# Transformer layer: modulated feed-forwards around an attention and recurrent mixer

A Trainium2 kernel in raw Bass, and a series of changes to it. Each change is traced through the code, then its result is given.

The kernel runs one layer with channels on partitions and 512 tokens along the free axis: a feed-forward, a mixer and a second feed-forward, each with a norm and with shift, scale and gate columns from nine modulation blocks. Weights stream in units into two `raw` slots; the scalar engine rounds each unit into `whi`, the vector engine (GpSimd for the first two units) writes the remainder to `wlo`, and the tensor engine issues three matmuls per 128-wide block into PSUM. Modulation blocks 0 and 1 are accumulated by `ada_add` into `fin`, summed over partitions by `mod_sum` and given their bias by `mod_bias`. Blocks 2 to 8 are row products with `csr`, which `ada_row` reduces into `modt` within the steps of the first feed-forward. Each engine has its own instruction stream, and counting semaphores such as `unit_used`, `ada_added`, `mod_summed` and `mod_ready` order the streams and the dependent instructions within one stream.

## The inputs

The reference program's inputs, by name, type and shape:

~~~text
x: float32 [1, 512, 1024]
c: float32 [1, 1024]
w_ada: float32 [1, 1024, 9216]
b_ada: float32 [1, 9216]
ffn1_norm: float32 [1, 1024]
ffn1_w1: float32 [1, 1024, 2816]
ffn1_w3: float32 [1, 1024, 2816]
ffn1_w2: float32 [1, 2816, 1024]
mix_norm: float32 [1, 1024]
w_in: float32 [1, 1024, 3584]
hg_lb_fwd: float32 [2, 512]
hg_lb_bwd: float32 [2, 512]
hg_out_norm: float32 [1, 128]
rg_conv_w: float32 [1, 4, 512]
rg_conv_b: float32 [1, 512]
rg_wa_fwd: float32 [1, 8, 64, 64]
rg_ba_fwd: float32 [1, 512]
rg_wx_fwd: float32 [1, 8, 64, 64]
rg_bx_fwd: float32 [1, 512]
rg_lam_fwd: float32 [1, 512]
rg_wa_bwd: float32 [1, 8, 64, 64]
rg_ba_bwd: float32 [1, 512]
rg_wx_bwd: float32 [1, 8, 64, 64]
rg_bx_bwd: float32 [1, 512]
rg_lam_bwd: float32 [1, 512]
w_out: float32 [1, 1024, 1024]
ffn2_norm: float32 [1, 1024]
ffn2_w1: float32 [1, 1024, 2816]
ffn2_w3: float32 [1, 1024, 2816]
ffn2_w2: float32 [1, 2816, 1024]
final_norm: float32 [1024]
~~~

## The kernel

This version passes the check below. Parts that the changes do not touch are left out, as marked.

~~~python
from contextlib import ExitStack
import numpy as np
import concourse.bass as bass
from concourse import mybir
F32 = mybir.dt.float32
F32R = mybir.dt.float32r
U8 = mybir.dt.uint8
ALU = mybir.AluOpType
ACT = mybir.ActivationFunctionType
P = 128
T = 512
D = 1024
FF = 2816
KD = D // P
KF = FF // P
TC = T // P
HEADS = 4
RT = 4
N_MOD = 9
EPS = 1e-6
UNIT = KD * P
HALF_UNITS = KF // 2
PAIR_UNITS = HALF_UNITS - 4
LEVELS = (64, 32, 16, 8, 4, 2, 1)
U_FFN1 = 0
U_MIX = U_FFN1 + 3 * KF
N_Z = 28
U_OUT = U_MIX + N_Z
U_FFN2 = U_OUT + 8
N_UNITS = U_FFN2 + 3 * KF
Z_UNITS = ([("v", 0), ("v", 1)] + [("rx", i) for i in range(4)] + [("v", 2), ("v", 3)]
# ... lines 32 to 34 left out
EVACS = [sum(w != "v" for w, _ in Z_UNITS[:m + 1]) for m in range(len(Z_UNITS))]
TANH_MIN = -1.0 + 2.0 ** -24
OUT_BLOCKS = ([(k, o) for k in range(6) for o in range(4)] + [(k, o) for k in range(5) for o in (4, 5)]
              + [(k, o) for k in (6, 7) for o in range(4)] + [(k, o) for k in (5, 6, 7) for o in (4, 5)]
              + [(k, o) for o in (6, 7) for k in range(KD)])
Z_COLUMN = {"q": 0, "f": 512, "b": 1024, "v": 1536, "g": 2048, "rx": 2560, "gate": 3072}
MODS = ("sc1", "sh1", "g1", "sh2", "sc2", "g2", "sh3", "sc3", "g3")
MOD_AT = {"sh1": 0, "sc1": 1, "g1": 2, "sh2": 3, "sc2": 4, "g2": 5, "sh3": 6, "sc3": 7, "g3": 8}
VEC = {}
_at = 0
for _name, _n in (("c", 8), ("b_ada", 72), ("norm0", 8), ("norm1", 8), ("norm2", 8), ("norm3", 8),
                  ("lb", 16), ("hg_norm", 1), ("conv_w", 16), ("conv_b", 4), ("ba", 8), ("bx", 8), ("lam", 8)):
    VEC[_name] = _at
    _at += _n
N_VEC = _at
def build(nc, xt, wu, wada, c_rows, vecs_in, bd_in, consts_in, out):
    with ExitStack() as ctx:
        place = [nc.sbuf_base + (-nc.sbuf_base) % 64]
        def at(name, shape, dt, offset):
            n = int(np.prod(shape[1:])) * (1 if dt == U8 else 4)
            return nc.alloc_sbuf_tensor_at(name, shape, dt, offset=offset), offset + (n + 63) // 64 * 64
        def sb(name, shape, dt=F32):
            t, place[0] = at(name, shape, dt, place[0])
            return t
        def sem(name):
            return ctx.enter_context(nc.semaphore(name))
        x = sb("x", [P, KD, T])
        h_at = place[0]
        hhi = sb("hhi", [P, KD, T], F32R)
        hlo = sb("hlo", [P, KD, T], F32R)
        raw = sb("raw", [P, 2, UNIT])
        whi = sb("whi", [P, 2, UNIT], F32R)
        wlo = sb("wlo", [P, 2, UNIT], F32R)
        vecs = sb("vecs", [P, N_VEC])
        ident = sb("ident", [P, P])
        ones = sb("ones", [P, P])
        epst = sb("epst", [P, 1])
        cs = sb("cs", [P, KD])
        mods = sb("mods", [P, N_MOD * KD])
        scale = sb("scale", [P, 3 * KD])
        gates = sb("gates", [P, 3 * KD])
        rms = sb("rms", [P, TC])
        rinv = sb("rinv", [P, TC])
        tmp = sb("tmp", [P, 2, T])
        small = sb("small", [P, 136])
        sp4, nsp4 = small[:, 0:8], small[:, 8:16]
        lbm, omh = small[:, 16:24], small[:, 24:32]
        nomh, omk = small[:, 120:128], small[:, 128:136]
        half_b, half_gain = small[:, 56:72], small[:, 72:73]
        arena = place[0]
        off = arena
        ghi, off = at("ghi", [P, KF, T], F32R, off)
        glo, off = at("glo", [P, KF, T], F32R, off)
        sq, off = at("sq", [P, 4, T], F32, off)
        silu_sb, off = at("silu_sb", [P, T], F32, off)
        g32, off = at("g32", [P, T], F32, off)
        ada, off = at("ada", [P, 4, D], F32, off)
        acc, off = at("acc", [P, D], F32, off)
        csr, _ = at("csr", [P, D], F32, off)
        modt, _ = at("modt", [P, 2 * KD], F32, off + D * 4)
        fin, off = at("fin", [P, D], F32, off)
        outt, _ = at("outt", [P, KD, T], F32, arena)
        yhi, _ = at("yhi", [P, KD, T], F32R, h_at)
        ylo, _ = at("ylo", [P, KD, T], F32R, h_at + KD * T * 4)
        off = arena
        vn, off = at("vn", [P, TC, T], F32, off)
        pt, off = at("pt", [P, TC * TC, P], F32, off)
        w3, off = at("w3", [P, 2, 3, T], F32, off)
        cum, off = at("cum", [P, 2, 2, T], F32, off)
# ... lines 104 to 107 left out
        far, off = at("far", [P, 4, P], F32, off)
        tot, off = at("tot", [P, 2, TC], F32, off)
        etot, off = at("etot", [P, 2, 2, TC], F32, off)
        lgend, off = at("lgend", [P, TC], F32, off)
        masks, off = at("masks", [P, 7, P], U8, off)
        resets, off = at("resets", [P, T], F32, off)
# ... lines 114 to 126 left out
        psum = ctx.enter_context(nc.psum_tensor("psum", [P, 8, T], F32))
        bank = [psum[:, b, :] for b in range(8)]
        modp = psum[:, 5, 0:8]
        def sums(n):
            return bank[(6, 6, 0, 6, 7)[n]][:, 0:TC]
        def rb(n):
            return bank[(7, 7, 1, 7, 7)[n]]
        vecs_loaded, x_loaded, mix_loaded = sem("vecs_loaded"), sem("x_loaded"), sem("mix_loaded")
        ada_first = [sem(f"ada_first{i}") for i in range(4)]
        ada_loaded = [sem(f"ada_loaded{i}") for i in range(4)]
        raw_loaded = [sem(f"raw_loaded{i}") for i in range(2)]
        hi_done, lo_done, unit_used = sem("hi_done"), sem("lo_done"), sem("unit_used")
        ones_set, cs_done, small_done = sem("ones_set"), sem("cs_done"), sem("small_done")
        ada_added, mod_summed, mod_ready = sem("ada_added"), sem("mod_summed"), sem("mod_ready")
        cols_ready = sem("cols_ready")
        c_loaded, csr_done = sem("c_loaded"), sem("csr_done")
        sq_done, sq_added, sq_used = sem("sq_done"), sem("sq_added"), sem("sq_used")
        rms_done, rinv_done = sem("rms_done"), sem("rinv_done")
        rb_done, htmp_done = sem("rb_done"), sem("htmp_done")
        hhi_done, hlo_done = sem("hhi_done"), sem("hlo_done")
        zq_done, gelu_done = sem("zq_done"), sem("gelu_done")
        silu_done, gate_prod, ghi_done, glo_done = sem("silu_done"), sem("gate_prod"), sem("ghi_done"), sem("glo_done")
        x_ready, out_ready, stored = sem("x_ready"), sem("out_ready"), sem("stored")
        masks_set = sem("masks_set")
        v_copied, z_evac, rxp_zero = sem("v_copied"), sem("z_evac"), sem("rxp_zero")
# ... lines 152 to 154 left out
        rg_step, rg_scanned = sem("rg_step"), sem("rg_scanned")
        clamped, k_done, ln_done = sem("clamped"), sem("k_done"), sem("ln_done")
        cum_step, cum_ready, tot_ready, etot_done = sem("cum_step"), sem("cum_ready"), sem("tot_ready"), sem("etot_done")
        dif_done, dec_done, qk_done, far_done = sem("dif_done"), sem("dec_done"), sem("qk_done"), sem("far_done")
        scored, blk_copied, blk_masked = sem("scored"), sem("blk_copied"), sem("blk_masked")
        pv_done, osb_done, osq_done, osum_done = sem("pv_done"), sem("osb_done"), sem("osq_done"), sem("osum_done")
        orms_done, orinv_done, orb_done = sem("orms_done"), sem("orinv_done"), sem("orb_done")
        on_step, on_done, yrg_done, yhi_done, y_ready = (sem("on_step"), sem("on_done"), sem("yrg_done"),
                                                         sem("yhi_done"), sem("y_ready"))
        def vec(name, i=0, n=1):
            return vecs[:, VEC[name] + i:VEC[name] + i + n]
        def mod(name, i=0, n=1):
            m = MODS.index(name) * KD + i
            return mods[:, m:m + n]
        SHIFT = ("sh1", "sh2", "sh3")
        STEPS = 4 + len(LEVELS)
        STEPS_AT = ([[0], [1, 2]] + [[g + 1] for g in range(2, 10)],
                    [[0, 1], [2], [3, 4], [5, 6], [7], [8, 9], [10]])
        QG_COUNT = {z: 1 + sum(w in "qg" for w, _ in Z_UNITS[:m]) for m, z in enumerate(Z_UNITS) if z[0] in "qg"}
        def gate_bank(dr, ct):
            return 6 - 4 * (dr and ct % 2)
        def evac_wait(eng, h, s):
            if s < 4:
                eng.wait_ge(blk_copied, 4 * h + s + 1)
            else:
                eng.wait_ge(blk_masked, (STEPS - 4) * h + s - 3)
        def step_before(h, s, n):
            g = STEPS * h + s - n
            return (g // STEPS, g % STEPS) if g >= 0 else None
        block = ctx.enter_context(nc.Block())
        @block.sync
        def _(sp_):
            sp_.dma_start(vecs[:], vecs_in).then_inc(vecs_loaded, 16)
            sp_.dma_start(ident[:], consts_in[:, 0:P]).then_inc(vecs_loaded, 16)
            for k in range(4):
                sp_.dma_start(ada[:, k, :], wada[k]).then_inc(ada_first[k], 16)
            for i in range(2):
                n = KD // 2
                sp_.dma_start(x[:, n * i:n * i + n, :], xt[T * i:T * i + T].rearrange("(d p) t -> p d t", p=P)
                              ).then_inc(x_loaded, 16)
            for k in range(4, 16):
                sp_.wait_ge(ada_added, k - 3)
                sp_.dma_start(ada[:, k % 4, :], wada[k]).then_inc(ada_first[k % 4], 16)
            for u in range(2):
                sp_.dma_start(raw[:, u, :], wu[u]).then_inc(raw_loaded[u], 16)
            with sp_.Fori(1, N_UNITS // 2) as j:
                for s in range(2):
# ... lines 202 to 209 left out
        def _(pool):
            def add_squares(n, part):
                if part == 0:
                    pool.wait_ge(sq_done, KD * n + 4)
                    nc.gpsimd.tensor_tensor(sq[:, 0:2, :], sq[:, 0:2, :], sq[:, 2:4, :], ALU.add).then_inc(sq_added, 1)
                    pool.wait_ge(sq_added, 4 * n + 1)
                    nc.gpsimd.tensor_tensor(sq[:, 0, :], sq[:, 0, :], sq[:, 1, :], ALU.add).then_inc(sq_added, 1)
                else:
                    pool.wait_ge(sq_done, KD * n + 6)
                    nc.gpsimd.tensor_tensor(sq[:, 0, :], sq[:, 0, :], sq[:, 1, :], ALU.add).then_inc(sq_added, 1)
                    pool.wait_ge(sq_done, KD * n + 7)
                    pool.wait_ge(sq_added, 4 * n + 3)
                    nc.gpsimd.tensor_tensor(sq[:, 0, :], sq[:, 0, :], sq[:, 2, :], ALU.add).then_inc(sq_added, 1)
            add_squares(0, 0)
            add_squares(0, 1)
            for k in range(8):
                pool.wait_ge(ada_added, 13 + k)
                pool.dma_start(ada[:, k % 4, :], wada[16 + k]).then_inc(ada_loaded[k % 4], 16)
                if k == 3:
                    for u in range(2):
                        pool.wait_ge(hi_done, u + 1)
                        nc.gpsimd.tensor_tensor(wlo[:, u, :], raw[:, u, :], whi[:, u, :], ALU.subtract
                                                ).then_inc(lo_done, 1)
                    pool.wait_ge(mod_summed, 2)
                    pool.dma_start(csr[:], c_rows).then_inc(c_loaded, 16)
            with pool.Fori(3, N_MOD) as j:
                for k in range(8):
                    pool.wait_ge(ada_added, 8 * j + (k - 3))
                    pool.dma_start(ada[:, k % 4, :], wada[bass.ds(8 * j + k, 1)].rearrange("a p n -> p (a n)")
                                   ).then_inc(ada_loaded[k % 4], 16)
            add_squares(1, 0)
            add_squares(1, 1)
            pool.wait_ge(unit_used, U_MIX)
            pool.wait_ge(sq_used, 3 * 2)
            pool.dma_start(bd[:], bd_in).then_inc(mix_loaded, 16)
            pool.dma_start(mask_f, consts_in[:, P + T:P + T + 7 * P]).then_inc(mix_loaded, 16)
            pool.dma_start(resets[:], consts_in[:, P:P + T]).then_inc(mix_loaded, 16)
            def square_a(dr, ct):
                gi = RT * dr + ct
                pool.wait_ge(a_done, gi + 1)
                if gi >= 2:
                    pool.wait_ge(one_a2, gi - 1)
                nc.gpsimd.tensor_tensor(a2[:, ct % 2, :], ra[:, ct, :], ra[:, ct, :], ALU.mult).then_inc(a2_done, 1)
            for ct in range(RT):
                square_a(0, ct)
            pool.wait_ge(masks_set, 1)
            for h in range(HEADS):
                p = h % 2
                pool.wait_ge(tot_ready, 2 * (h + 1))
                if h:
                    pool.wait_ge(dec_done, 9 * h)
                nc.gpsimd.tensor_tensor(dif[:, 1].rearrange("p l (c t) -> p l c t", c=TC),
                                        tot[:].unsqueeze(3).broadcast_to([P, 2, TC, P]),
                                        cum[:, p].rearrange("p l (c t) -> p l c t", c=TC),
                                        ALU.subtract).then_inc(dif_done, 1)
                for i, hw in enumerate(LEVELS):
                    e = i + 2
                    if e > 2:
                        pool.wait_ge(dec_done, 9 * h + e - 1)
                    c5 = cum[:, p].rearrange("p l (n two w) -> p l n two w", two=2, w=hw)
                    d5 = dif[:, e % 2].rearrange("p l (n two w) -> p l n two w", two=2, w=hw)
# ... lines 271 to 283 left out
        def _(act):
            def hi(j, slot):
                act.wait_ge(raw_loaded[slot], 16 * (j + 1))
                if not (isinstance(j, int) and j == 0):
                    act.wait_ge(unit_used, 2 * j + (slot - 1))
                nc.scalar.activation(whi[:, slot, :], raw[:, slot, :], ACT.Copy).then_inc(hi_done, 1)
            def hi_u(u):
                if u < N_UNITS:
                    hi(u // 2, u % 2)
            def square(n, d):
                if n == 0:
                    act.wait_ge(x_loaded, 16 * 2)
                else:
                    act.wait_ge(x_ready, KD * (n - 1) + d + 1)
                if d >= 4:
                    act.wait_ge(sq_used, 3 * n + 1)
                elif n:
                    act.wait_ge(sq_used, 3 * n)
                nc.scalar.activation(sq[:, d % 4, :], x[:, d, :], ACT.Square).then_inc(sq_done, 1)
            def root(n):
                act.wait_ge(sq_used, 3 * (n + 1))
                nc.scalar.activation(rms[:], sums(n), ACT.Sqrt, bias=epst[:], scale=1.0 / D).then_inc(rms_done, 1)
            def h_upper(n):
                if n == 0:
                    act.wait_ge(mod_ready, 2)
                for d in range(KD):
                    act.wait_ge(htmp_done, KD * n + d + 1)
                    nc.scalar.activation(hhi[:, d, :], tmp[:, d % 2, :], ACT.Identity,
                                         bias=mod(SHIFT[n], d)).then_inc(hhi_done, 1)
            def up_step(n, f, fp, i):
                j = (U_FFN1, U_FFN2)[n] // 2 + 2 * i + fp
                hi(j + 1, 0)
                act.wait_ge(unit_used, 2 * j + 1)
                if not (isinstance(f, int) and KF * n + f == 0):
                    act.wait_ge(gate_prod, f + KF * n)
                nc.scalar.activation(silu_sb[:], bank[fp], ACT.Silu).then_inc(silu_done, 1)
                if isinstance(f, int) and KF * n + f == 0:
                    act.wait_ge(c_loaded, 16)
                    nc.scalar.activation(csr[:], csr[:], ACT.Silu).then_inc(csr_done, 1)
                hi(j + 1, 1)
                act.wait_ge(gate_prod, f + (KF * n + 1))
                nc.scalar.activation(ghi[:, bass.ds(f, 1), :].rearrange("p a t -> p (a t)"), g32[:],
                                     ACT.Copy).then_inc(ghi_done, 1)
            def ffn_up(n):
                for fp in range(2):
                    up_step(n, fp, fp, 0)
                nc.scalar.preload_act_table(ACT.Silu)
                with act.Fori(1, KF // 2) as i:
                    for fp in range(2):
                        up_step(n, 2 * i + fp, fp, i)
            def ffn_down(n):
                norm = (1, 3)[n]
                u0 = (U_FFN1, U_FFN2)[n] + 2 * KF
                nc.scalar.preload_act_table(ACT.Sqrt)
                for half in range(2):
                    u = u0 + HALF_UNITS * half
                    hi_u(u + 2)
                    if half:
                        for d in range(4):
                            square(norm, d)
                    with act.Fori(0, (PAIR_UNITS if half else HALF_UNITS - 1) // 2) as i:
                        for s in range(2):
                            v = u + 3 + s
                            hi(i + v // 2, v % 2)
                for d in range(4, KD):
                    if d < 7:
                        hi_u(u + PAIR_UNITS + d - 2)
                    square(norm, d)
                root(norm)
                hi_u(u + HALF_UNITS + 1)
            act.wait_ge(vecs_loaded, 32)
            nc.scalar.activation(cs[:], vec("c", 0, 8), ACT.Silu).then_inc(cs_done, 1)
            act.wait_ge(small_done, 1)
            nc.scalar.activation(small[:, 32:40], small[:, 32:40], ACT.Exp).then_inc(cs_done, 1)
# ... lines 358 to 370 left out
            def z_bank(m):
                act.wait_ge(unit_used, U_MIX + m + 1)
                return bank[m % 2]
# ... lines 374 to 422 left out
            def rg_exp(dr, ct):
                gi = RT * dr + ct
                act.wait_ge(tanh_done, gi + 1)
                nc.scalar.activation(ra[:, ct, :], ra[:, ct, :], ACT.Exp, bias=nsp4[:, gi:gi + 1],
                                     scale=nsp4[:, gi:gi + 1]).then_inc(a_done, 1)
            def rg_root(dr):
                for ct in range(RT):
                    act.wait_ge(one_a2, RT * dr + ct + 1)
                    nc.scalar.activation(rt[:, ct, :], rt[:, ct, :], ACT.Sqrt).then_inc(root_done, 1)
# ... lines 432 to 469 left out
            def o_root(h):
                act.wait_ge(osum_done, h + 1)
                nc.scalar.activation(rms[:], sums(4), ACT.Sqrt, bias=epst[:],
                                     scale=1.0 / P).then_inc(orms_done, 1)
            def gelu(k):
                act.wait_ge(z_evac, EVACS[zi[("gate", k)]])
                nc.scalar.activation(gg[:, k, :], gg[:, k, :], ACT.Gelu_apprx_tanh).then_inc(gelu_done, 1)
# ... lines 477 to 563 left out
        def _(dve):
            def lo(j, slot):
                dve.wait_ge(hi_done, 2 * j + (slot + 1))
                nc.vector.tensor_tensor(wlo[:, slot, :], raw[:, slot, :], whi[:, slot, :],
                                        ALU.subtract).then_inc(lo_done, 1)
            def lo_u(u):
                if u < N_UNITS:
                    lo(u // 2, u % 2)
            def ada_add(j, k):
                dve.wait_ge(ada_first[k % 4], 32 * j + 16 * (k // 4 + 1))
                if not (j == 0 and k == 0):
                    dve.wait_ge(ada_added, 8 * j + k)
                dst = acc
                if k == 7:
                    dst = fin
                    if j:
                        dve.wait_ge(mod_summed, j)
                if k == 0:
                    nc.vector.tensor_scalar(dst[:], ada[:, k % 4, :], cs[:, k:k + 1], None,
                                            ALU.mult).then_inc(ada_added, 1)
                else:
                    nc.vector.scalar_tensor_tensor(dst[:], ada[:, k % 4, :], cs[:, k:k + 1], acc[:], ALU.mult,
                                                   ALU.add).then_inc(ada_added, 1)
            def ada_row(j, k):
                dve.wait_ge(ada_loaded[k % 4], 32 * j + (16 * (k // 4 + 1) - 64))
                if isinstance(j, int) and j == 2:
                    dve.wait_ge(csr_done, 1)
                    dve.wait_ge(mod_summed, 2)
                elif k == 0:
                    dve.wait_ge(mod_ready, 1 * j)
                nc.vector.tensor_tensor_reduce(ada[:, k % 4, :], ada[:, k % 4, :], csr[:], 1.0, 0.0, ALU.mult, ALU.add,
                                               modt[:, k:k + 1]).then_inc(ada_added, 1)
            def mod_bias(j):
                dve.wait_ge(mod_summed, j + 1)
                nc.vector.tensor_tensor(mods[:, bass.ds(8 * j, 8)], modp, vecs[:, bass.ds(8 * j + VEC["b_ada"], 8)],
                                        ALU.add).then_inc(mod_ready, 1)
            def mod_rows(j):
                dve.wait_ge(ada_added, 8 * j + 8)
                nc.vector.tensor_tensor(mods[:, bass.ds(8 * j, 8)], modt[:, 0:8],
                                        vecs[:, bass.ds(8 * j + VEC["b_ada"], 8)], ALU.add).then_inc(mod_ready, 1)
            def rms_inverse(n, done, r_done):
                dve.wait_ge(done, n + 1)
                nc.vector.reciprocal(rinv[:], rms[:]).then_inc(r_done, 1)
            def h_split(n):
                dve.wait_ge(rb_done, n + 1)
                dve.wait_ge(cols_ready, 2 * n + 1)
                for d in range(KD + 1):
                    if n == 0 and d == 1:
                        mod_bias(1)
                        dve.wait_ge(mod_ready, 2)
                    if d < KD:
                        if d >= 2:
                            dve.wait_ge(hlo_done, KD * n + d - 1)
                        nc.vector.scalar_tensor_tensor(tmp[:, d % 2, :], x[:, d, :], scale[:, KD * n + d:KD * n + d + 1],
                                                       rb(n), ALU.mult, ALU.mult).then_inc(htmp_done, 1)
                    if d:
                        dve.wait_ge(hhi_done, KD * n + d)
                        nc.vector.scalar_tensor_tensor(hlo[:, d - 1, :], tmp[:, (d - 1) % 2, :], mod(SHIFT[n], d - 1),
                                                       hhi[:, d - 1, :], ALU.add, ALU.subtract).then_inc(hlo_done, 1)
            def up_step(n, f, fp, i, mod_j=None):
                j = (U_FFN1, U_FFN2)[n] // 2 + 2 * i + fp
                ks = range(4 * fp, 4 * fp + 4) if mod_j is not None else ()
                lo(j + 1, 0)
                for k in ks[0:2]:
                    ada_row(mod_j, k)
                dve.wait_ge(unit_used, 2 * j + 2)
                dve.wait_ge(silu_done, f + (KF * n + 1))
                if not (isinstance(f, int) and KF * n + f == 0):
                    dve.wait_ge(glo_done, f + KF * n)
                nc.vector.tensor_tensor(g32[:], silu_sb[:], bank[2 + fp], ALU.mult).then_inc(gate_prod, 1)
                lo(j + 1, 1)
                dve.wait_ge(ghi_done, f + (KF * n + 1))
                nc.vector.tensor_tensor(glo[:, bass.ds(f, 1), :].rearrange("p a t -> p (a t)"), g32[:],
                                        ghi[:, bass.ds(f, 1), :].rearrange("p a t -> p (a t)"),
                                        ALU.subtract).then_inc(glo_done, 1)
                for k in ks[2:4]:
                    ada_row(mod_j, k)
            def update(n, d, src):
                if n == 1:
                    dve.wait_ge(unit_used, U_OUT + max(OUT_BLOCKS.index((KD - 1, d)) // 8 + 1, 5 + (d > 1)))
                else:
                    dve.wait_ge(unit_used, (U_FFN1, U_FFN2)[n // 2] + 2 * KF + HALF_UNITS
                                + (0 if d < 4 else PAIR_UNITS + d - 3))
                nc.vector.scalar_tensor_tensor(x[:, d, :], src, gates[:, KD * n + d:KD * n + d + 1], x[:, d, :],
                                               ALU.mult, ALU.add).then_inc(x_ready, 1)
            def columns(n):
                g, sc = ("g1", "g2", "g3")[n], ("sc2", "sc3")[n] if n < 2 else None
                dve.wait_ge(mod_ready, N_MOD)
                nc.vector.tensor_scalar(gates[:, KD * n:KD * n + KD], mod(g, 0, KD), (0.5, 1.0, 0.5)[n], None,
                                        ALU.mult).then_inc(cols_ready, 1)
# ... lines 654 to 656 left out
            def ffn_down(n):
                branch, u0 = (0, 2)[n], (U_FFN1, U_FFN2)[n] + 2 * KF
                columns(branch)
                dve.wait_ge(cols_ready, (3, 6)[n])
                for half in range(2):
                    u = u0 + HALF_UNITS * half
                    lo_u(u + 2)
                    if n == 0 and half == 0:
                        small_values()
                    if half:
                        for d in range(4):
                            update(branch, d, bank[4 + d])
                    with dve.Fori(0, (PAIR_UNITS if half else HALF_UNITS - 1) // 2) as i:
                        for s in range(2):
                            v = u + 3 + s
                            lo(i + v // 2, v % 2)
                for d in range(4, KD):
                    if d < 7:
                        lo_u(u + PAIR_UNITS + d - 2)
                    update(branch, d, bank[d - 4])
                rms_inverse((1, 3)[n], rms_done, rinv_done)
                lo_u(u + HALF_UNITS + 1)
# ... lines 679 to 682 left out
            def step(ins):
                chain[0] += 1
                ins.then_inc(cum_step, 1)
                dve.wait_ge(cum_step, chain[0])
# ... lines 687 to 721 left out
            for k in range(8):
                ada_add(0, k)
            for k in range(8):
                ada_add(1, k)
                if k == 3:
                    mod_bias(0)
                if k == 4:
                    rms_inverse(0, rms_done, rinv_done)
            dve.wait_ge(mod_ready, 1)
            nc.vector.scalar_tensor_tensor(scale[:, 0:KD], mod("sc1", 0, KD), 1.0, vec("norm0", 0, KD), ALU.add,
                                           ALU.mult).then_inc(cols_ready, 1)
            h_split(0)
            for fp in range(2):
                up_step(0, fp, fp, 0, 2)
            mod_rows(2)
            with dve.Fori(1, 7) as i:
                for fp in range(2):
                    up_step(0, 2 * i + fp, fp, i, i + 2)
                mod_rows(i + 2)
            with dve.Fori(7, KF // 2) as i:
                for fp in range(2):
                    up_step(0, 2 * i + fp, fp, i)
            ffn_down(0)
            h_split(1)
            zi = {u: m for m, u in enumerate(Z_UNITS)}
            nc.vector.memset(rxp[:, :, 0:2], 0.0).then_inc(rxp_zero, 1)
# ... lines 748 to 764 left out
            def one_minus_a2(dr, ct):
                dve.wait_ge(a2_done, RT * dr + ct + 1)
                nc.vector.scalar_tensor_tensor(rt[:, ct, :], a2[:, ct % 2, :], 1.0, rt[:, ct, :], ALU.add,
                                               ALU.mult).then_inc(one_a2, 1)
            rg = [0]
            def recur(dr, ct):
                def rstep(ins):
                    rg[0] += 1
                    ins.then_inc(rg_step, 1)
                    dve.wait_ge(rg_step, rg[0])
# ... lines 775 to 845 left out
            def far_scores(h):
                decayed(h, 0)
                decayed(h, 1)
                decay_far(h)
# ... lines 850 to 858 left out
            def o_norm(h):
                dve.wait_ge(orb_done, h + 1)
                dve.wait_ge(osb_done, h + 1)
                nc.vector.scalar_tensor_tensor(on[:, h, :], osb, half_gain, rb(4), ALU.mult,
                                               ALU.mult).then_inc(on_step, 1)
                dve.wait_ge(on_step, h + 1)
                nc.vector.tensor_tensor(on[:, h, :], on[:, h, :], sg[:, h, :], ALU.mult).then_inc(on_done, 1)
            def y_rg(k):
                dve.wait_ge(gelu_done, k + 1)
                dve.wait_ge(rg_scanned, RT + k + 1)
                nc.vector.scalar_tensor_tensor(hr[:, k, :], hr[:, k, :], 0.5, gg[:, k, :], ALU.mult,
                                               ALU.mult).then_inc(yrg_done, 1)
            def y_lower(k):
                dve.wait_ge(yhi_done, k + 1)
                src = hr[:, k, :] if k < RT else on[:, k - RT, :]
                nc.vector.tensor_tensor(ylo[:, k, :], src, yhi[:, k, :], ALU.subtract).then_inc(y_ready, 1)
# ... lines 875 to 961 left out
            ffn_down(1)
            dve.wait_ge(rb_done, 4)
            for d in range(KD):
                nc.vector.scalar_tensor_tensor(outt[:, d, :], x[:, d, :], vec("norm3", d), rb(3), ALU.mult,
                                               ALU.mult).then_inc(out_ready, 1)
        @block.tensor
        def _(pe):
            def three(dst, slot, col, rhi, rlo, start, stop):
                a, b = whi[:, slot, col:col + P], wlo[:, slot, col:col + P]
                nc.tensor.matmul(dst, a, rhi, start=start, stop=False)
                nc.tensor.matmul(dst, a, rlo, start=False, stop=False)
                return nc.tensor.matmul(dst, b, rhi, start=False, stop=stop)
            def up_step(n, f, fp, i):
                j = (U_FFN1, U_FFN2)[n] // 2 + 2 * i + fp
                if isinstance(f, int) and f == 0:
                    for t in range(KD + 2):
                        for s, k in ((0, t), (1, t - 2)):
                            if not 0 <= k < KD:
                                continue
                            if k == 0:
                                pe.wait_ge(lo_done, 2 * j + 1 + s)
                            if s == 0:
                                pe.wait_ge(hlo_done, KD * (0, 2)[n] + k + 1)
                            ins = three(bank[2 * s], s, k * P, hhi[:, k, :], hlo[:, k, :], k == 0, k == KD - 1)
                            if k == KD - 1:
                                ins.then_inc(unit_used, 1)
                    return
                for s in range(2):
                    pe.wait_ge(lo_done, 2 * j + (s + 1))
                    if not (isinstance(f, int) and f < 2) or n:
                        pe.wait_ge((silu_done, gate_prod)[s], f + (KF * n - 1))
                    for k in range(KD):
                        ins = three(bank[2 * s + fp], s, k * P, hhi[:, k, :], hlo[:, k, :], k == 0, k == KD - 1)
                    ins.then_inc(unit_used, 1)
            def mod_sum(j):
                pe.wait_ge(ada_added, 8 * j + 8)
                if not (isinstance(j, int) and j == 0):
                    pe.wait_ge(mod_ready, 1 * j)
                for t in range(KD):
                    ins = nc.tensor.matmul(modp[:, t:t + 1], fin[:, t * P:(t + 1) * P], ones[:, 0:1], start=True,
                                           stop=True)
                ins.then_inc(mod_summed, 1)
            def down_unit(half, slot, rhs, first, last, wait_for):
                wait_for()
# ... lines 1006 to 1011 left out
            def rhs_of(k):
                return lambda t: tuple(g[:, bass.ds(k + t, 1), :].rearrange("p a t -> p (a t)") for g in (ghi, glo))
            def ffn_down(n):
                u0 = (U_FFN1, U_FFN2)[n] + 2 * KF
                for half in range(2):
                    u = u0 + HALF_UNITS * half
                    def wait_for(u=u, half=half):
                        pe.wait_ge(lo_done, u + 1)
                        if half == 0:
                            pe.wait_ge(glo_done, KF * n + 2)
                            pe.wait_ge(mod_ready, N_MOD)
                        else:
                            pe.wait_ge(glo_done, KF * n + KF)
                    down_unit(half, u % 2, rhs_of(0), True, False, wait_for)
                    with pe.Fori(0, (PAIR_UNITS - 1 if half else HALF_UNITS - 3) // 2) as i:
                        for s in range(2):
                            v = u + 1 + s
                            def wait_in(v=v, s=s, half=half):
                                pe.wait_ge(lo_done, 2 * i + (v + 1))
                                if half == 0:
                                    pe.wait_ge(glo_done, 4 * i + (KF * n + 4 + 2 * s))
                            down_unit(half, v % 2, rhs_of(4 * i + (2 + 2 * s)), False, False, wait_in)
                    if half == 0:
                        for s in range(2):
                            v = u + HALF_UNITS - 2 + s
                            def wait_last(v=v, s=s):
                                pe.wait_ge(lo_done, v + 1)
                                pe.wait_ge(glo_done, KF * n + KF - 2 + 2 * s)
                            down_unit(0, v % 2, rhs_of(KF - 4 + 2 * s), False, s == 1, wait_last)
                norm_sums((1, 3)[n], 0)
                for d in range(4):
                    v = u0 + HALF_UNITS + PAIR_UNITS + d
                    pe.wait_ge(lo_done, v + 1)
                    for k in range(8):
                        rhi, rlo = rhs_of(KF - 8 + k)(0)
                        ins = three(bank[d], v % 2, k * P, rhi, rlo, False, k == 7)
                    ins.then_inc(unit_used, 1)
# ... lines 1049 to 1060 left out
            def keep_busy(b, n):
                for _ in range(n):
                    nc.tensor.matmul(bank[b][:, 0:P], ident[:], ones[:], start=True, stop=True)
# ... lines 1064 to 1071 left out
            def spread_roots(dst):
                for c in range(TC):
                    ins = nc.tensor.matmul(dst[:, c * P:(c + 1) * P], rinv[:, c:c + 1].broadcast_to([P, P]), ident[:],
                                           start=True, stop=True)
                return ins
            def norm_rb(n):
                pe.wait_ge(rinv_done, n + 1)
                spread_roots(rb(n)).then_inc(rb_done, 1)
            pe.wait_ge(vecs_loaded, 32)
            pe.wait_ge(ones_set, 2)
            pe.wait_ge(sq_done, 1)
            keep_busy(4, 11)
            norm_sums(0, 0)
            mod_sum(0)
            keep_busy(4, 7)
            norm_sums(0, 1)
            norm_sums(0, 2)
            keep_busy(4, 3)
            norm_rb(0)
            keep_busy(4, 8)
            mod_sum(1)
            keep_busy(4, 8)
            for fp in range(2):
                up_step(0, fp, fp, 0)
            with pe.Fori(1, KF // 2) as i:
                for fp in range(2):
                    up_step(0, 2 * i + fp, fp, i)
            ffn_down(0)
            norm_turn(1, 5)
            zi = {u: m for m, u in enumerate(Z_UNITS)}
            def z_half(m, part):
# ... lines 1103 to 1106 left out
                if what == "v":
                    k = 2 * i + part
                    if i == 0:
                        pe.wait_ge(hlo_done, KD + k + 1)
                    elif part == 0:
                        pe.wait_ge(hlo_done, KD + 2 * i + 2)
                    a, b = (w[:, u % 2, part * T:(part + 1) * T] for w in (whi, wlo))
                    for c in range(TC):
                        dst, cc = bank[2 + c], slice(c * P, (c + 1) * P)
                        nc.tensor.matmul(dst, hhi[:, k, cc], a, start=(k == 0), stop=False)
# ... lines 1117 to 1129 left out
            def z_unit(m):
                z_half(m, 0)
                z_half(m, 1)
# ... lines 1133 to 1144 left out
            def scores(h, s):
                before = step_before(h, s, 2)
                if before is None:
                    pe.wait_ge(v_copied, TC)
                else:
                    evac_wait(pe, *before)
                dst = bank[4 + (STEPS * h + s) % 2]
                QF, KB, KF_, QB = qk[:, 0, 0, :], qk[:, 0, 1, :], qk[:, 1, 0, :], qk[:, 1, 1, :]
                def c(a, i):
                    return a[:, i * P:(i + 1) * P]
# ... lines 1155 to 1191 left out
            def o_rb(h):
                pe.wait_ge(orinv_done, h + 1)
                spread_roots(rb(4)).then_inc(orb_done, 1)
            def out_blocks(first, behind):
                for n in range(first, behind):
# ... lines 1197 to 1250 left out
def _block_units(w, blocks):
    b = w.reshape(-1, P, KD, P).transpose(0, 2, 1, 3)
    k, o = (np.array(v) for v in zip(*blocks))
    return b[k, o].reshape(-1, 8, P, P).transpose(0, 2, 1, 3).reshape(-1, P, UNIT)
def _col_units(w):
    n = w.shape[1] // P
    return w.reshape(KD, P, n, P).transpose(2, 1, 0, 3).reshape(n, P, UNIT)
def _cols(v):
    return np.ascontiguousarray(v).reshape(-1, P).T
def layout(inputs):
    i = {k: np.asarray(v) for k, v in inputs.items()}
    units = []
    down = ([(k, o) for k in range(KF) for o in range(4)] + [(k, o) for k in range(2 * PAIR_UNITS) for o in range(4, KD)]
            + [(k, o) for o in range(4, KD) for k in range(2 * PAIR_UNITS, KF)])
    def ffn(w1, w3, w2):
        units.append(np.stack([_col_units(w1), _col_units(w3)], axis=1).reshape(2 * KF, P, UNIT))
        units.append(_block_units(w2, down))
    ffn(i["ffn1_w1"][0], i["ffn1_w3"][0], i["ffn1_w2"][0])
    w_in = i["w_in"][0]
    v = w_in[:, Z_COLUMN["v"]:Z_COLUMN["v"] + T].reshape(4, 2, P, T).transpose(0, 2, 1, 3).reshape(4, P, UNIT)
    z = _col_units(w_in)
    units.append(np.stack([v[t] if what == "v" else z[Z_COLUMN[what] // P + t] for what, t in Z_UNITS]))
    w_out = i["w_out"][0]
    units.append(_block_units(np.concatenate([w_out[T:], w_out[:T]]), OUT_BLOCKS))
    ffn(i["ffn2_w1"][0], i["ffn2_w3"][0], i["ffn2_w2"][0])
    order = [MOD_AT[m] for m in MODS]
    w = i["w_ada"][0]
    head = w.reshape(KD, P, N_MOD, D).transpose(2, 0, 1, 3)[order[:2]].reshape(2 * KD, P, D)
    rows = w.reshape(D, N_MOD, KD, P).transpose(1, 2, 3, 0)[order[2:]].reshape((N_MOD - 2) * KD, P, D)
    wada = np.concatenate([head, rows])
    vecs = [_cols(i["c"][0]), _cols(i["b_ada"][0].reshape(N_MOD, D)[order].reshape(-1)),
            _cols(i["ffn1_norm"][0]), _cols(i["mix_norm"][0]), _cols(i["ffn2_norm"][0]), _cols(i["final_norm"]),
            _cols(i["hg_lb_fwd"][0]), _cols(i["hg_lb_bwd"][0]), _cols(i["hg_lb_fwd"][1]), _cols(i["hg_lb_bwd"][1]),
            _cols(i["hg_out_norm"][0]), _cols(i["rg_conv_w"][0].reshape(-1)), _cols(i["rg_conv_b"][0])]
    for a, b in (("rg_ba_fwd", "rg_ba_bwd"), ("rg_bx_fwd", "rg_bx_bwd"), ("rg_lam_fwd", "rg_lam_bwd")):
        vecs += [_cols(i[a][0]), _cols(i[b][0])]
    bd = np.zeros((P, 4, RT, P), np.float32)
    for w, name in enumerate(("rg_wa_fwd", "rg_wx_fwd", "rg_wa_bwd", "rg_wx_bwd")):
        for n in range(8):
            o = 64 * (n % 2)
            bd[o:o + 64, w, n // 2, o:o + 64] = i[name][0, n]
    xor = np.arange(P)[:, None] ^ np.arange(P)[None, :]
    mask = np.stack([xor < w for w in (64, 32, 16, 8, 4, 2, 1)], axis=1).astype(np.float32)
    resets = np.ones((P, T), np.float32)
    resets[:, ::P] = 0.0
    return {
        "xt": np.ascontiguousarray(i["x"][0].T), "wu": np.ascontiguousarray(np.concatenate(units)),
        "wada": np.ascontiguousarray(wada),
        "c_rows": np.ascontiguousarray(np.broadcast_to(i["c"][0], (P, D))), "vecs": np.ascontiguousarray(np.concatenate(vecs, axis=1)),
        "bd": bd, "consts": np.concatenate([np.eye(P, dtype=np.float32), resets, mask.reshape(P, 7 * P)], axis=1),
    }
def kernel(**inputs):
    import concourse.bacc as bacc
    from concourse.bass_utils import run_bass_kernel_spmd
    nc = bacc.Bacc("TRN2", target_bir_lowering=False, num_devices=1)
    arrays = layout(inputs)
    aps = [nc.dram_tensor(n, a.shape, mybir.dt.from_np(a.dtype), kind="ExternalInput").ap() for n, a in arrays.items()]
    out = nc.dram_tensor("out", (D, T), F32, kind="ExternalOutput").ap()
    build(nc, *aps, out)
    r = run_bass_kernel_spmd(nc, [arrays], core_ids=[0])
    return np.ascontiguousarray(r.results[0]["out"].T)[None]
~~~

## The check

Each version is built for the chip and then run in the instruction-level simulator with its race detector on. The run must end, and the outputs must be finite and agree with the reference within bounds. A version can fail by a data race (a PSUM bank conflict among them), a semaphore race, a deadlock, NaN or inf, wrong values, a read of memory that it has not written, or a refusal by the build. The simulator fills memory that was never written with NaN and refuses most reads of bytes that still belong to an earlier tile.

## Change 1, to the kernel above

This one passes the check and is taken as given; a later change starts from it.

~~~diff
--- before.py
+++ after.py
@@ -570,14 +570,17 @@
                 if u < N_UNITS:
                     lo(u // 2, u % 2)
             def ada_add(j, k):
-                dve.wait_ge(ada_first[k % 4], 32 * j + 16 * (k // 4 + 1))
-                if not (j == 0 and k == 0):
+                if isinstance(j, int) and j < 2:
+                    dve.wait_ge(ada_first[k % 4], 32 * j + 16 * (k // 4 + 1))
+                else:
+                    dve.wait_ge(ada_loaded[k % 4], 32 * j + (16 * (k // 4 + 1) - 64))
+                if not (isinstance(j, int) and j == 0 and k == 0):
                     dve.wait_ge(ada_added, 8 * j + k)
                 dst = acc
                 if k == 7:
                     dst = fin
-                    if j:
-                        dve.wait_ge(mod_summed, j)
+                    if not (isinstance(j, int) and j == 0):
+                        dve.wait_ge(mod_summed, 1 * j)
                 if k == 0:
                     nc.vector.tensor_scalar(dst[:], ada[:, k % 4, :], cs[:, k:k + 1], None,
                                             ALU.mult).then_inc(ada_added, 1)
~~~

## Change 2, on top of change 1

~~~diff
--- before.py
+++ after.py
@@ -47,7 +47,7 @@
     VEC[_name] = _at
     _at += _n
 N_VEC = _at
-def build(nc, xt, wu, wada, c_rows, vecs_in, bd_in, consts_in, out):
+def build(nc, xt, wu, wada, vecs_in, bd_in, consts_in, out):
     with ExitStack() as ctx:
         place = [nc.sbuf_base + (-nc.sbuf_base) % 64]
         def at(name, shape, dt, offset):
@@ -230,8 +230,6 @@
                         pool.wait_ge(hi_done, u + 1)
                         nc.gpsimd.tensor_tensor(wlo[:, u, :], raw[:, u, :], whi[:, u, :], ALU.subtract
                                                 ).then_inc(lo_done, 1)
-                    pool.wait_ge(mod_summed, 2)
-                    pool.dma_start(csr[:], c_rows).then_inc(c_loaded, 16)
             with pool.Fori(3, N_MOD) as j:
                 for k in range(8):
                     pool.wait_ge(ada_added, 8 * j + (k - 3))
@@ -317,9 +315,6 @@
                 if not (isinstance(f, int) and KF * n + f == 0):
                     act.wait_ge(gate_prod, f + KF * n)
                 nc.scalar.activation(silu_sb[:], bank[fp], ACT.Silu).then_inc(silu_done, 1)
-                if isinstance(f, int) and KF * n + f == 0:
-                    act.wait_ge(c_loaded, 16)
-                    nc.scalar.activation(csr[:], csr[:], ACT.Silu).then_inc(csr_done, 1)
                 hi(j + 1, 1)
                 act.wait_ge(gate_prod, f + (KF * n + 1))
                 nc.scalar.activation(ghi[:, bass.ds(f, 1), :].rearrange("p a t -> p (a t)"), g32[:],
@@ -587,23 +582,10 @@
                 else:
                     nc.vector.scalar_tensor_tensor(dst[:], ada[:, k % 4, :], cs[:, k:k + 1], acc[:], ALU.mult,
                                                    ALU.add).then_inc(ada_added, 1)
-            def ada_row(j, k):
-                dve.wait_ge(ada_loaded[k % 4], 32 * j + (16 * (k // 4 + 1) - 64))
-                if isinstance(j, int) and j == 2:
-                    dve.wait_ge(csr_done, 1)
-                    dve.wait_ge(mod_summed, 2)
-                elif k == 0:
-                    dve.wait_ge(mod_ready, 1 * j)
-                nc.vector.tensor_tensor_reduce(ada[:, k % 4, :], ada[:, k % 4, :], csr[:], 1.0, 0.0, ALU.mult, ALU.add,
-                                               modt[:, k:k + 1]).then_inc(ada_added, 1)
             def mod_bias(j):
                 dve.wait_ge(mod_summed, j + 1)
                 nc.vector.tensor_tensor(mods[:, bass.ds(8 * j, 8)], modp, vecs[:, bass.ds(8 * j + VEC["b_ada"], 8)],
                                         ALU.add).then_inc(mod_ready, 1)
-            def mod_rows(j):
-                dve.wait_ge(ada_added, 8 * j + 8)
-                nc.vector.tensor_tensor(mods[:, bass.ds(8 * j, 8)], modt[:, 0:8],
-                                        vecs[:, bass.ds(8 * j + VEC["b_ada"], 8)], ALU.add).then_inc(mod_ready, 1)
             def rms_inverse(n, done, r_done):
                 dve.wait_ge(done, n + 1)
                 nc.vector.reciprocal(rinv[:], rms[:]).then_inc(r_done, 1)
@@ -628,7 +610,7 @@
                 ks = range(4 * fp, 4 * fp + 4) if mod_j is not None else ()
                 lo(j + 1, 0)
                 for k in ks[0:2]:
-                    ada_row(mod_j, k)
+                    ada_add(mod_j, k)
                 dve.wait_ge(unit_used, 2 * j + 2)
                 dve.wait_ge(silu_done, f + (KF * n + 1))
                 if not (isinstance(f, int) and KF * n + f == 0):
@@ -640,7 +622,7 @@
                                         ghi[:, bass.ds(f, 1), :].rearrange("p a t -> p (a t)"),
                                         ALU.subtract).then_inc(glo_done, 1)
                 for k in ks[2:4]:
-                    ada_row(mod_j, k)
+                    ada_add(mod_j, k)
             def update(n, d, src):
                 if n == 1:
                     dve.wait_ge(unit_used, U_OUT + max(OUT_BLOCKS.index((KD - 1, d)) // 8 + 1, 5 + (d > 1)))
@@ -736,12 +718,14 @@
             h_split(0)
             for fp in range(2):
                 up_step(0, fp, fp, 0, 2)
-            mod_rows(2)
             with dve.Fori(1, 7) as i:
                 for fp in range(2):
                     up_step(0, 2 * i + fp, fp, i, i + 2)
-                mod_rows(i + 2)
-            with dve.Fori(7, KF // 2) as i:
+                mod_bias(i + 1)
+            for fp in range(2):
+                up_step(0, 14 + fp, fp, 7)
+            mod_bias(8)
+            with dve.Fori(8, KF // 2) as i:
                 for fp in range(2):
                     up_step(0, 2 * i + fp, fp, i)
             ffn_down(0)
@@ -1096,7 +1080,11 @@
             keep_busy(4, 8)
             for fp in range(2):
                 up_step(0, fp, fp, 0)
-            with pe.Fori(1, KF // 2) as i:
+            with pe.Fori(1, 8) as i:
+                up_step(0, 2 * i, 0, i)
+                mod_sum(i + 1)
+                up_step(0, 2 * i + 1, 1, i)
+            with pe.Fori(8, KF // 2) as i:
                 for fp in range(2):
                     up_step(0, 2 * i + fp, fp, i)
             ffn_down(0)
@@ -1277,10 +1265,7 @@
     units.append(_block_units(np.concatenate([w_out[T:], w_out[:T]]), OUT_BLOCKS))
     ffn(i["ffn2_w1"][0], i["ffn2_w3"][0], i["ffn2_w2"][0])
     order = [MOD_AT[m] for m in MODS]
-    w = i["w_ada"][0]
-    head = w.reshape(KD, P, N_MOD, D).transpose(2, 0, 1, 3)[order[:2]].reshape(2 * KD, P, D)
-    rows = w.reshape(D, N_MOD, KD, P).transpose(1, 2, 3, 0)[order[2:]].reshape((N_MOD - 2) * KD, P, D)
-    wada = np.concatenate([head, rows])
+    wada = i["w_ada"][0].reshape(KD, P, N_MOD, D).transpose(2, 0, 1, 3)[order].reshape(N_MOD * KD, P, D)
     vecs = [_cols(i["c"][0]), _cols(i["b_ada"][0].reshape(N_MOD, D)[order].reshape(-1)),
             _cols(i["ffn1_norm"][0]), _cols(i["mix_norm"][0]), _cols(i["ffn2_norm"][0]), _cols(i["final_norm"]),
             _cols(i["hg_lb_fwd"][0]), _cols(i["hg_lb_bwd"][0]), _cols(i["hg_lb_fwd"][1]), _cols(i["hg_lb_bwd"][1]),
@@ -1298,8 +1283,7 @@
     resets[:, ::P] = 0.0
     return {
         "xt": np.ascontiguousarray(i["x"][0].T), "wu": np.ascontiguousarray(np.concatenate(units)),
-        "wada": np.ascontiguousarray(wada),
-        "c_rows": np.ascontiguousarray(np.broadcast_to(i["c"][0], (P, D))), "vecs": np.ascontiguousarray(np.concatenate(vecs, axis=1)),
+        "wada": np.ascontiguousarray(wada), "vecs": np.ascontiguousarray(np.concatenate(vecs, axis=1)),
         "bd": bd, "consts": np.concatenate([np.eye(P, dtype=np.float32), resets, mask.reshape(P, 7 * P)], axis=1),
     }
 def kernel(**inputs):
~~~

The change computes modulation blocks 2 to 8 with `ada_add`, `mod_sum` and `mod_bias`, drops the `csr` path, and lays out all of `wada` like its former head. Two things are to be checked: whether the waits on `ada_added`, `mod_summed` and `mod_ready` protect `fin` and `modp` without a circular wait, and whether each `wada` block and its `ada_loaded` count match what `ada_add` reads.

The eighth `ada_add` of block j writes `fin` behind `dve.wait_ge(mod_summed, 1 * j)`, after `mod_sum(j - 1)` has read it. `mod_sum(j)` waits for `ada_added` at `8 * j + 8` and for `mod_ready` at j, which `mod_bias(j - 1)` raises after reading `modp`. `mod_bias(j)` waits for `mod_summed` at j + 1.

On tensor trip i, `mod_sum(i + 1)` needs `ada_add(i + 1, 7)` and `mod_bias(i)`, both in the vector engine's trip i - 1, or before its loop for i = 1. Those need tensor steps up to 2i - 1 and `mod_sum(i)`, all issued before tensor trip i, so the waits form no circle. `mod_bias(8)` brings `mod_ready` to 9, equal to `N_MOD`.

Row 8j + k of the new `wada` holds input rows 128k to 128k + 127 of block `order[j]`, which `ada_add` scales by `cs[:, k:k + 1]`. GpSimd loads it into slot `k % 4` once `ada_added` is 8j + k - 3, when that slot's previous row is consumed. Block j's two loads per slot bring `ada_loaded` to 32j - 48 and 32j - 32, the values `ada_add` awaits.

Verdict: it passes the check.

Result: the version passed the check.

## Change 3, to the kernel above

~~~diff
--- before.py
+++ after.py
@@ -224,6 +224,9 @@
             add_squares(0, 1)
             for k in range(8):
                 pool.wait_ge(ada_added, 13 + k)
+                if k == 4:
+                    pool.wait_ge(mod_summed, 2)
+                    pool.dma_start(csr[:], c_rows).then_inc(c_loaded, 16)
                 pool.dma_start(ada[:, k % 4, :], wada[16 + k]).then_inc(ada_loaded[k % 4], 16)
                 if k == 3:
                     for u in range(2):
~~~

The change adds a load of `c_rows` into `csr`, behind a wait on `mod_summed`, before the `k == 4` load of `ada`, and keeps the load at `k == 3`. Two things are to be checked: whether `csr` holds the `Silu` result, with no write in flight, at every `ada_row`, and whether `c_loaded` at 16 means that all loading of `csr` is over before the in-place `Silu`.

After the load at `k == 3`, the scalar engine applies `Silu` to `csr` in place and raises `csr_done` to 1. `ada_row(2, 0)` and `ada_row(2, 1)` stand next to each other in `ks[0:2]`; both wait for `csr_done` at 1 and `mod_summed` at 2, and both read `csr[:]`. On the GpSimd queue, trip `k == 4` waits for `ada_added` at 17, which is the increment of `ada_row(2, 0)`. Its `mod_summed` wait for 2 was already met at `k == 3`. The added transfer into `csr` is therefore released when row 0 finishes, and no wait covers row 1, which reads `csr` while the transfer writes it.

`c_loaded` reaches 16 from the first load alone, because the second is issued only after `ada_row(2, 0)`, hence after `csr_done`. The `Silu` reads complete data. Yet 16 is not the end of loading: the second load takes the count to 32 after the `Silu` emitted for `KF * n + f == 0` has run. It leaves raw `c` in `csr`, so the remaining rows lose their activation.

Verdict: it fails with a data race.

Result: the version failed with a data race.

~~~text
RaceCondition: Single-core race (core 0)
WRITE(csr_74) without proper synchronization with prior op READ(csr_74) which is DVE instruction #47, but this WRITE is only synchronized with DVE instructions through #46. The current op is SDMA packets on SWDGE queue 0 (qPoolDynamic) engines 0,1,2,3,4,5,6,7,8,9,10,11,12,13,14,15 (#5 on engine 0).
Prior Instruction I-1536 : DVE TENSOR_TENSOR_REDUCE wait:S[mod_summed]>=2 out=[dt.float32@ada_72_set+1024:[[4096, 128], [1, 1024]], dt.float32@modt_75_set+1:[[16, 128], [1, 1]]] in=[dt.float32@ada_72_set+1024:[[4096, 128], [1, 1024]], dt.float32@csr_74_set:[[1024, 128], [1, 1024]], 0, 1] isa_opcode=174 verify=True op_name=TENSOR_TENSOR_REDUCE rd1_en=True subdim=0 shape=CustomDveShape.TTSS imm2=0.0 row=1 perf_max=0 stateful=False 
[cut]
~~~

## Change 4, to the kernel above

~~~diff
--- before.py
+++ after.py
@@ -589,8 +589,6 @@
                 if isinstance(j, int) and j == 2:
                     dve.wait_ge(csr_done, 1)
                     dve.wait_ge(mod_summed, 2)
-                elif k == 0:
-                    dve.wait_ge(mod_ready, 1 * j)
                 nc.vector.tensor_tensor_reduce(ada[:, k % 4, :], ada[:, k % 4, :], csr[:], 1.0, 0.0, ALU.mult, ALU.add,
                                                modt[:, k:k + 1]).then_inc(ada_added, 1)
             def mod_bias(j):
~~~

The change removes from `ada_row` the wait on `mod_ready` that preceded the first row of each block after block 2. Two things are to be checked: whether `mod_rows(j - 1)` is ordered to finish reading `modt[:, 0:8]` before `ada_row(j, 0)` writes `modt[:, 0:1]`, and whether the wait on `ada_added` in `mod_rows` still covers all eight columns of its own block.

`mod_rows(2)` reads `modt[:, 0:8]` and raises `mod_ready` to 3 when it completes. The next vector instructions are `lo(j + 1, 0)` of step 2 and then `ada_row(3, 0)`, which writes `modt[:, 0:1]`. The `lo` waits on `hi_done`, which the scalar engine raises without regard to `modt`. `ada_row(3, 0)` now waits only for `ada_loaded[0]` at 48. That load was released by `ada_added` at 21, the increment of `ada_row(2, 4)`, which precedes `mod_rows(2)`. No wait between the two instructions includes completion of the read, so the write of column 0 is unordered against it and the race detector objects.

In `mod_rows(j)`, `ada_added` at `8 * j + 8` counts 16 adds of blocks 0 and 1 and eight rows for each block from 2 to j, so all eight columns are covered.

It is the check's rule that is broken here. On the chip the vector queue is strictly first-in first-out, a 1024-element subtraction lies between, and the Trainium skill's page "VectorE: DVE Perf Modes" reports that one intervening operation removes the same-engine read-after-write hazard it measured.

Verdict: it fails with a data race.

Result: the version failed with a data race.

~~~text
RaceCondition: Single-core race (core 0)
WRITE(modt_75) without proper synchronization with prior op READ(modt_75) which is DVE instruction #68, but this WRITE is only synchronized with DVE instructions through #67.
Prior Instruction I-1577 : DVE TensorTensor wait:S[ada_added]>=24 out=[dt.float32@mods_60_set+16:[[72, 128], [1, 8]]] in=[dt.float32@modt_75_set:[[16, 128], [1, 8]], dt.float32@vecs_55_set+24:[[173, 128], [1, 8]]] op=AluOpType.add  update:S[mod_ready]++1
[cut]
~~~
